# A change to a kernel

A Trainium2 kernel in raw Bass. Each change is traced through the code before it is run; then its result is given, and at the end why.

## The inputs

From the reference program:

~~~python
D_MODEL = 1024
BATCH = 1
SEQ = 256
DEPTH = 1
DEC_BATCH = 1
DEC_SEQ = 1024
PAST_LEN = 128
GRID_W = 64
Q_BLOCK = 128
ROPE_THETA = 10000.0
NORM_EPS = 1e-6
GQA_HEADS = 8
GQA_KV_HEADS = 2
GQA_HEAD_DIM = 64
MLA_HEADS = 8
MLA_Q_RANK = 256
MLA_KV_RANK = 128
MLA_NOPE_DIM = 64
MLA_ROPE_DIM = 32
MLA_V_DIM = 64
GQA_WIDTH = GQA_HEADS * GQA_HEAD_DIM
MLA_WIDTH = MLA_HEADS * MLA_V_DIM
MIX_WIDTH = GQA_WIDTH + MLA_WIDTH
IN_SPLITS = (GQA_WIDTH, GQA_KV_HEADS * GQA_HEAD_DIM, GQA_KV_HEADS * GQA_HEAD_DIM, MLA_Q_RANK, MLA_KV_RANK, MLA_ROPE_DIM)
IN_WIDTH = sum(IN_SPLITS)
D_FF = -(-8 * D_MODEL // (3 * 256)) * 256
kernel_name = 'hymba_gqa_mla_deepnorm_adaln_encoder'
_drawn_inputs = setup_inputs
def setup_inputs(seed: int = 0) -> dict:
    key = jax.random.key(seed)
    ks = jax.random.split(key, 24)
    beta = (8.0 * DEPTH) ** -0.25
    def dense(k, shape, fan_in, mult=1.0):
        return jax.random.normal(k, shape, jnp.float32) * (fan_in ** -0.5) * mult
    def gain(k, n):
        return 1.0 + 0.1 * jax.random.normal(k, (DEPTH, n), jnp.float32)
    def bias(k, n):
        return 0.02 * jax.random.normal(k, (DEPTH, n), jnp.float32)
    return {
        'x_prompt': jax.random.normal(ks[0], (BATCH, SEQ, D_MODEL), jnp.float32),
        'x_sample': jax.random.normal(ks[1], (DEC_BATCH, DEC_SEQ, D_MODEL), jnp.float32),
        'c_prompt': jax.random.normal(ks[2], (BATCH, D_MODEL), jnp.float32),
        'c_sample': jax.random.normal(ks[3], (DEC_BATCH, D_MODEL), jnp.float32),
        'w_ada': dense(ks[4], (DEPTH, D_MODEL, 6 * D_MODEL), D_MODEL, 0.5),
        'b_ada': bias(ks[5], 6 * D_MODEL),
        'w_in': dense(ks[6], (DEPTH, D_MODEL, IN_WIDTH), D_MODEL),
        'gqa_q_norm': gain(ks[7], GQA_HEAD_DIM),
        'gqa_k_norm': gain(ks[8], GQA_HEAD_DIM),
        'mla_q_norm': gain(ks[9], MLA_Q_RANK),
        'w_uq': dense(ks[10], (DEPTH, MLA_Q_RANK, MLA_HEADS * (MLA_NOPE_DIM + MLA_ROPE_DIM)), MLA_Q_RANK),
        'mla_kv_norm': gain(ks[11], MLA_KV_RANK),
        'w_ukv': dense(ks[12], (DEPTH, MLA_KV_RANK, MLA_HEADS * (MLA_NOPE_DIM + MLA_V_DIM)), MLA_KV_RANK),
        'grp_norm_a': gain(ks[13], GQA_WIDTH),
        'grp_norm_b': gain(ks[14], MLA_WIDTH),
        'w_out': dense(ks[15], (DEPTH, MIX_WIDTH, D_MODEL), MIX_WIDTH, beta),
        'ln1_g': gain(ks[16], D_MODEL),
        'ln1_b': bias(ks[17], D_MODEL),
        'w_gate': dense(ks[18], (DEPTH, D_MODEL, D_FF), D_MODEL),
        'w_up': dense(ks[19], (DEPTH, D_MODEL, D_FF), D_MODEL),
        'w_down': dense(ks[20], (DEPTH, D_FF, D_MODEL), D_FF, beta),
        'ln2_g': gain(ks[21], D_MODEL),
        'ln2_b': bias(ks[22], D_MODEL),
    }
def setup_inputs(seed=0):
    import zlib
    import numpy as np
    out = dict(_drawn_inputs(seed))
    spreads = {}
    factors = {'b_ada': 3.548,
     'gqa_q_norm': 8.0,
     'gqa_k_norm': 8.0,
     'mla_q_norm': 8.0,
     'mla_kv_norm': 4.025,
     'grp_norm_a': 5.232,
     'grp_norm_b': 5.749,
     'ln1_b': 2.883,
     'ln2_b': 2.851}
    for name, (base, spread) in spreads.items():
        noise = np.random.default_rng([zlib.crc32(name.encode()), seed]).standard_normal(out[name].shape)
        drawn = base * np.exp(spread * noise) if base else spread * noise
        out[name] = __import__('jax').numpy.asarray(drawn.astype(out[name].dtype))
    for name, factor in factors.items():
        out[name] = (out[name] * factor).astype(out[name].dtype)
    return out
~~~

## The kernel

This version passes the check below. Parts that the changes do not touch are left out, as marked.

~~~python
import concourse.bass as bass
from concourse import mybir
from contextlib import ExitStack
F32 = mybir.dt.float32
F32R = mybir.dt.float32r
ALU = mybir.AluOpType
ACT = mybir.ActivationFunctionType
AX = mybir.AxisListType
P = 128
D = 1024
KT = D // P
S_PROMPT, S_SAMPLE = 256, 1024
TOK = S_PROMPT + S_SAMPLE
NT = TOK // P
NTP = S_PROMPT // P
EPS = 1e-6
HA, KVA, DA = 8, 2, 64
HM, NOPE, ROPE, VD = 8, 64, 32, 64
DM = NOPE + ROPE
RQ, RKV = 256, 128
# ... lines 21 to 24 left out
C_KR = C_KVL + RKV
W_IN = C_KR + ROPE
BANKS_H = [(0, 384), (384, 768), (768, W_IN)]
# ... lines 28 to 31 left out
def rows(ap, n=P):
    return ap.rearrange("(t p) m -> p t m", p=n)
class Link:
    def __init__(self, eng, sem, start=0):
        self.eng, self.sem, self.n = eng, sem, start
    def __call__(self, ins):
        self.n += 1
        ins.then_inc(self.sem, 1)
        self.eng.wait_ge(self.sem, self.n)
class Kernel:
    def __init__(self, nc, ctx, ins, outs):
        self.nc, self.ctx = nc, ctx
        self.i, self.o = ins, outs
        self.sems, self.first = ctx, []
    def sem(self, name):
        found = self.sems.enter_context(self.nc.semaphore(name))
# ... lines 48 to 53 stand in the diff
        return self.nc.dram_tensor(name, shape, F32, kind="Internal").ap()
def encoder_layer(nc, ins, outs):
    ctx = ExitStack()
    with ctx:
        k = Kernel(nc, ctx, ins, outs)
        k.bank = [ctx.enter_context(nc.psum_tensor(f"pair{b}", [P, 2, 512], F32)) for b in range(4)]
        k.ident = k.sb(ctx, "ident", [P, P])
# ... lines 61 to 64 left out
        parts = lambda name, shape: [k.dram(f"{name}_{s}_rows", shape) for s in ("hi", "lo")]
        k.qa_t = parts("qa_t", [HA * DA, TOK])
        k.ka_t = parts("ka_t", [KVA * DA, TOK])
        k.va = parts("va", [TOK, KVA * DA])
        k.qm_t = parts("qm_t", [HM * DM, TOK])
        k.kn_t = parts("kn_t", [HM * NOPE, TOK])
        k.kr_t = parts("kr_t", [ROPE, TOK])
        k.vm = parts("vm", [TOK, HM * VD])
        k.o = k.dram("o", [TOK, D])
        k.x1 = k.dram("x1", [TOK, D])
# ... lines 75 to 99 stand in the diff
                first_sems.close()
                k.u2 = [k.sb(k.u2_memory, f"u2_{s}", [P, KT, TOK], F32R, side="right") for s in ("hi", "lo")]
                columns = k.wo[0][:, :, :].rearrange("p j (s h m c) -> p h s m j c", s=2, h=2, m=2)
                k.wgu = [columns[:, h, :, :, :, :] for h in range(2)]
                w_out_lo_memory.close()
                k.raw_gu = k.sb(weights, "gate_up_raw", [P, 2, KT, P])
                k.raw_d = k.sb(weights, "down_raw", [P, D])
                k.wd = [k.sb(weights, f"down_{s}", [P, 2, D], F32R) for s in ("hi", "lo")]
                k.sg = k.sb(weights, "silu_gate", [P, 512])
                k.hf = k.sb(weights, "hidden_f32", [P, 512])
                k.gu_in, k.down_in, k.gu_hi, k.gu_lo = (k.sem(n) for n in ("gu_in", "down_in", "gu_hi", "gu_lo"))
# ... lines 111 to 116 stand in the diff
    if t < NTP:
        return k.i["x_prompt"][0, t * P:(t + 1) * P, :]
    return k.i["x_sample"][0, (t - NTP) * P:(t - NTP + 1) * P, :]
# ... lines 120 to 123 left out
def modulation(k, stage, block):
    nc = k.nc
    WIDE = 2 * D
    right = lambda name, shape: k.sb(stage, name, shape, side="right")
    wa = right("w_ada_first", [P, KT, WIDE])
# ... lines 129 to 135 stand in the diff
    mod_tr = k.sem("mod_tr")
    hi_done, lo_done = k.sem("w_hi_done"), k.sem("w_lo_done")
# ... lines 138 to 144 stand in the diff
    k.wada = k.i["w_ada"][0].rearrange("(p j) n -> p j n", j=KT)
    def load_w_ada(sp):
# ... lines 147 to 160 left out
    def add_bias(dve):
        dve.wait_ge(b_in, 16 * 4)
        dve.wait_ge(mod_done, KT)
        dve.tensor_tensor(mrow[:, :], bank(k, 5), bias[:, :], ALU.add).then_inc(mod_sum, 1)
    def split_hi(act, m):
        raw, hi = pieces[m][1:3]
        act.wait_ge(raw_in[m % 4], 16 * (m // 4 + 1))
        act.activation(hi, raw, ACT.Copy).then_inc(hi_done, 1)
    def split_lo(dve, m):
        raw, hi, lo = pieces[m][1:4]
# ... lines 171 to 174 left out
    def _(sp):
        for s, c in enumerate(("c_prompt", "c_sample")):
            with nc.allow_non_contiguous_dma(reason="two short vectors"):
                sp.dma_start(c_t[:, :, s:s + 1], k.i[c][0:1, :].rearrange("a (p j) -> p j a", j=KT)).then_inc(c_in, 16)
    @block.gpsimd
    def _(pool):
# ... lines 181 to 183 left out
        pool.dma_start(k.ident[:, :], k.i["ident"]).then_inc(ident_in, 16)
        for m, (src, raw, hi, lo) in enumerate(pieces):
            pool.wait_ge(mod_done, max(m + 1, AHEAD) if m < KT else KT)
            if m >= 4:
                pool.wait_ge(raw_in[m % 4], 16 * (m // 4))
            if m == len(pieces) - 1:
                pool.wait_ge(lo_done, 1)
            pool.dma_start(raw, src).then_inc(raw_in[m % 4], 16)
        pool.wait_ge(ident_in, 16)
    @block.scalar
    def _(act):
# ... lines 195 to 197 left out
        act.wait_ge(c_in, 32)
        act.wait_ge(c_zero, 1)
        act.activation(k.silu_c[:, :, 0:2], c_t[:, :, :], ACT.Silu).then_inc(c_ready, 1)
def projections(k, stage, block):
    nc = k.nc
    early = lambda name, shape: k.sb(k.early, name, shape)
    xt = early("x_tile", [P, 2, D])
    stats = early("x_stats", [P, 2, 12])
    mv = early("x_mean_var", [P, 2, 2])
    std = early("x_std", [P, 2, 1])
    xh = early("x_hat", [P, 2, D])
    modt = early("mod_in_t", [P, 2, 2, KT])
# ... lines 210 to 213 left out
    sb = lambda name, shape, dt=F32: k.sb(stage, name, shape, dt)
    uf = sb("u_t", [P, KT, P])
    u = [sb(f"u_{s}", [P, 2, KT, P], F32R) for s in ("hi", "lo")]
# ... lines 217 to 225 left out
    lath = [sb(f"latents_t_{s}", [P, 3, P], F32R) for s in ("hi", "lo")]
    qms = sb("q_mla", [P, 2, HM * DM])
    mrot = sb("q_mla_rotated", [P, HM, ROPE])
    kvs = sb("kv_mla", [P, 2, 2, HM * NOPE])
    q_tr, q_trh = sb("qa_tr", [P, 4, P]), sb("qa_tr_hi", [P, 4, P], F32R)
    k_tr, k_trh = sb("ka_tr", [P, 2, P]), sb("ka_tr_hi", [P, 2, P], F32R)
    qm_tr, qm_trh = sb("qm_tr", [DM, HM, P]), sb("qm_tr_hi", [DM, HM, P], F32R)
# ... lines 233 to 238 stand in the diff
        return (xt[0:DM, 0, :].rearrange("p (h c) -> p h c", h=HM), xt[0:DM, 1, :].rearrange("p (h c) -> p h c", h=HM).bitcast(F32R),
                xh[:, 0, 0:512].rearrange("p (h c) -> p h c", h=4), xh[:, 0, 512:].rearrange("p (h c) -> p h c", h=4).bitcast(F32R))
# ... lines 241 to 243 left out
    t_ready, t_free = k.sem("pj_t_ready"), k.sem("pj_t_free")
    uf_ready, u_hi, u_ready = k.sem("uf_ready"), k.sem("pj_u_hi"), k.sem("pj_u_ready")
    h_ready, h_free = k.sem("h_ready"), k.sem("h_free")
    qm_ready, qm_free, kv_ready, kv_free = (k.sem(n) for n in ("qm_ready", "qm_free", "kv_ready", "kv_free"))
# ... lines 248 to 251 left out
    out_v, out_q, out_k, out_qm, out_kn, out_vm = (k.sem(n) for n in ("out_va", "out_qa", "out_ka", "out_qm", "out_kn", "out_vm"))
    va_hi, q_hi, k_hi, qm_hi, kn_hi, vm_hi = (k.sem(n) for n in ("va_hi_done", "qa_hi_done", "ka_hi_done", "qm_hi_done", "kn_hi_done", "vm_hi_done"))
    va_lo, q_lo, k_lo, qm_lo, kn_lo, vm_lo = (k.sem(n) for n in ("va_lo_done", "qa_lo_done", "ka_lo_done", "qm_lo_done", "kn_lo_done", "vm_lo_done"))
# ... lines 255 to 257 left out
    def after_modulation(eng):
        eng.wait_ge(k.lo_done, k.pieces)
    def groups(n):
        return ([0, 1] if n < NT else []) + ([2, 3, 4] if 0 <= n - 3 < NT else []) + ([5, 6, 7] if 0 <= n - 4 < NT else [])
    TURNS = range(NT + 5)
# ... lines 263 to 268 stand in the diff
            sp.dma_start(xt[:, t, :], xrow(k, t)).then_inc(x_in[t], 16)
        k.load_w_ada(sp)
        sp.dma_start(tab[:, :, :], rows(k.i["rope"])).then_inc(tabs_in, 16)
        sp.dma_start(inv_n[:, :], k.i["inv_n"].partition_broadcast(P)).then_inc(tabs_in, 16)
        for m, g in enumerate(("gqa_q_norm", "gqa_k_norm")):
            sp.dma_start(gain_qk[:, m, :], k.i[g][0, :].partition_broadcast(P)).then_inc(tabs_in, 16)
        sp.dma_start(gain_lat[:, 0:RQ], k.i["mla_q_norm"][0, :].partition_broadcast(P)).then_inc(tabs_in, 16)
        sp.dma_start(gain_lat[:, RQ:], k.i["mla_kv_norm"][0, :].partition_broadcast(P)).then_inc(tabs_in, 16)
# ... lines 277 to 280 left out
        for n in TURNS:
            if n + 3 < NT:
                load_x(n + 3)
            def store(dst, src, done):
                for d, x in zip(dst, src):
                    sp.dma_start(d, x).then_inc(done, 16)
            t = n - 2
            if 0 <= t < NT:
                sp.wait_ge(va_lo, t + 1)
                store([d[tcols(t), :] for d in k.va], [x[:, :].bitcast(F32) for x in va_s], out_v)
            t = n - 4
            if 0 <= t < NT:
                sp.wait_ge(q_lo, t + 1)
                store([rows(d)[:, :, tcols(t)] for d in k.qa_t], [q_trh[:, :, :].bitcast(F32), q_tr[:, :, :]], out_q)
# ... lines 295 to 300 stand in the diff
                q, qh, kn, knh = mla_tr(t)
                store([rows(d, DM)[:, :, tcols(t)] for d in k.qm_t], [qh.bitcast(F32), q], out_qm)
                sp.wait_ge(kn_lo, t + 1)
                store([rows(d)[:, :, tcols(t)] for d in k.kn_t], [knh.bitcast(F32), kn], out_kn)
            t = n - 4
# ... lines 306 to 314 stand in the diff
            m = number[n, g]
            if m >= 2:
                pe.wait_ge(t_free, m - 1)
            for q, src in enumerate(blocks):
                mm = pe.transpose(bank(k, m % 2)[0:cols_of(src), q * P:(q + 1) * P], src, k.ident[:, :])
            mm.then_inc(t_ready, 1)
        def h_bank(t, b):
            lo, hi = BANKS_H[b]
            if t >= 1:
                pe.wait_ge(h_free, 3 * (t - 1) + b + 1)
# ... lines 325 to 328 left out
            mm.then_inc(h_ready, 1)
        def h_first():
            for j in range(KT):
                pe.wait_ge(k.lo_done, j + 1)
                for b, (lo, hi) in enumerate(BANKS_H):
                    mm = three(pe, bank(k, 2 + b)[:, 0:hi - lo], [u[0][:, 0, j, :], u[1][:, 0, j, :]],
                               [w[:, j, lo:hi] for w in k.win], j == 0, j == KT - 1)
                    if j == KT - 1:
                        mm.then_inc(h_ready, 1)
        pe.wait_ge(k.ident_in, 16)
        for n in TURNS:
# ... lines 340 to 365 left out
            if 0 <= b < NT:
                pe.wait_ge(lath_ready, b + 1)
                for half in range(2):
                    if b >= 1:
                        pe.wait_ge(kv_free, 2 * (b - 1) + half + 1)
# ... lines 371 to 374 left out
                    mm.then_inc(qm_ready, 1)
# ... lines 376 to 388 left out
    def _(act):
# ... lines 390 to 392 left out
        def root_x(t):
            act.wait_ge(var_ready, t + 1)
            act.activation(std[:, t % 2, :], mv[:, t % 2, 1:2], ACT.Sqrt, bias=k.eps[:, 0:1]).then_inc(std_ready, 1)
        def h_copy(t, m):
            lo, hi = BANKS_H[m]
            act.wait_ge(h_ready, 3 * t + m + 1)
# ... lines 399 to 402 left out
            act.activation(hs[:, t % 2, lo:hi], bank(k, 2 + m)[:, 0:hi - lo], ACT.Copy).then_inc(h_free, 1)
# ... lines 404 to 408 left out
        for n in TURNS:
            a, b, c = n - 1, n - 3, n - 4
            if n < NT:
# ... lines 412 to 416 left out
                for g in range(2):
                    src = take(n, g)
# ... lines 419 to 424 left out
                    mm.then_inc(t_free, 1)
# ... lines 426 to 428 left out
            if n < NT:
                act.wait_ge(t_free, number[n, 1] + 1)
                if n >= 2:
                    act.wait_ge(h_ready, 3 * (n - 1))
# ... lines 433 to 440 left out
            if 0 <= n - 5 < NT:
                act.wait_ge(t_free, number[n - 1, 7] + 1)
# ... lines 443 to 459 left out
            if 0 <= b < NT:
                src = take(n, 2)
# ... lines 462 to 466 left out
            if 0 <= b < NT:
                src = take(n, 3)
# ... lines 469 to 471 left out
                src = take(n, 4)
# ... lines 473 to 488 left out
            if 0 <= c < NT:
# ... lines 490 to 492 left out
                for g in range(2):
                    src = take(n, 5 + g)
                    act.activation(q_out[:, 4 * g:4 * g + 4, :], src[0:DM, :].rearrange("p (q c) -> p q c", c=P), ACT.Copy).then_inc(t_free, 1)
                src = take(n, 7)
# ... lines 497 to 533 left out
    def _(dve):
        link = Link(dve, dv)
# ... lines 536 to 543 left out
        def moments(t):
# ... lines 545 to 547 left out
            dve.bn_aggr(mv[:, t % 2, :], stats[:, t % 2, :]).then_inc(var_ready, 1)
# ... lines 549 to 560 left out
        def x_hat(t):
# ... lines 562 to 566 left out
            dve.tensor_scalar(xh[:, t % 2, :], xt[:, t % 2, :], mv[:, t % 2, 0:1], std[:, t % 2, :], ALU.subtract, ALU.mult).then_inc(xhat_ready, 1)
        def mla_rope(t):
# ... lines 569 to 572 left out
            rope(x, x, tab[:, pos, 64:80], tab[:, pos, 80:96], HM, ROPE // 2, mrot[:, :, :]).then_inc(qm_roped, 1)
# ... lines 574 to 582 left out
        def split_latents(t):
            dve.wait_ge(t_free, number[t + 3, 2] + 1)
# ... lines 585 to 588 left out
        def norms(t):
# ... lines 590 to 596 left out
            dve.scalar_tensor_tensor(lat[:, t % 2, RQ:], h[:, C_KVL:C_KR], rn[:, heads + 1:heads + 2], gain_lat[:, RQ:], ALU.mult, ALU.mult).then_inc(lat_ready, 1)
# ... lines 598 to 611 left out
        def gqa_low(t):
            dve.wait_ge(q_hi, t + 1)
            low(q_tr[:, :, :], q_trh[:, :, :]).then_inc(q_lo, 1)
            dve.wait_ge(k_hi, t + 1)
            link(low(k_tr[:, 0, :], k_trh[:, 0, :]))
            low(k_tr[0:ROPE, 1, :], k_trh[0:ROPE, 1, :]).then_inc(k_lo, 1)
# ... lines 618 to 661 left out
def cols_of(src):
    n = 1
    for s in src.shape[1:]:
        n *= s
    return n
def attention(k, stage, block):
# ... lines 668 to 687 stand in the diff
    FIRST, HALF = 2 * D, 2 * D
    late_w = nc.alloc_sbuf_tensor_at("w_ada_late", [P, KT, HALF], F32, offset=k.wo_at)
# ... lines 690 to 694 left out
    for half, (g0, u0) in enumerate(((0, 2), (3, 5))):
        for j in range(KT):
# ... lines 697 to 703 stand in the diff
    m_tr, m_row, m_in = k.sem("max_tr"), k.sem("max_row"), k.sem("max_in")
    o_free, ot_ready, ot_free = k.sem("o_free"), k.sem("ot_ready"), k.sem("ot_free")
# ... lines 706 to 710 left out
    gqa = lambda g: g < HA
# ... lines 712 to 718 left out
    def arrived(n, loads):
        return 16 * sum(loads(i) for i in range(n % RING, n + 1, RING) if i > 0)
    S_BANKS = [k.bank[0], k.bank[1]]
    A_PAIR, O_PAIR = k.bank[2], k.bank[3]
    ITEMS, EARLY = UNITS, 3
# ... lines 724 to 729 stand in the diff
        h, i = (g + 1, EARLY + u) if u < ROWS_AT else (g + 2, u - ROWS_AT)
        return (h, i) if h < H else None
    uses = [("item", 0, i) for i in range(ITEMS)] + [("rows", 0)] + [("item", 1, i) for i in range(EARLY)]
    for g in range(H):
        for u in range(UNITS):
            if u == ROWS_AT and g + 1 < H:
                uses.append(("rows", g + 1))
# ... lines 737 to 759 left out
    def use_before(eng, m):
        before = m - 3 if m < ITEMS else m - 1
        if before >= 0:
            eng.wait_ge(a_free, before + 1)
    def load(eng, g):
        s = g % RING
        if g >= RING:
# ... lines 767 to 778 stand in the diff
        s = n % RING
        if n >= RING:
# ... lines 781 to 816 stand in the diff
                    sp.wait_ge(a_free, late_use(half) + 1)
                    for q in range(4):
                        at = FIRST + HALF * half + 512 * q
                        sp.dma_start(k.mod[:, at:at + 512], late_row[32 * q:32 * q + 2, half, :]).then_inc(late_out, 16)
        sp.wait_ge(late_out, 16 * 8)
    @block.gpsimd
    def _(pool):
        def store(g):
            tiles = slice(0, NT)
            if g == H - 1:
                pool.wait_ge(a_free, prompt_use() + 1)
                pool.dma_start(rows(k.o)[:, 0:NTP, g * VD:], on[:, g % 2, 0:NTP, :]).then_inc(o_first, 16)
                tiles = slice(NTP, NT)
            pool.wait_ge(a_free, out_use(g) + 1)
            pool.dma_start(rows(k.o)[:, tiles, g * VD:(g + 1) * VD], on[:, g % 2, tiles, :]).then_inc(o_out[g % 2], 16)
        def load_w_out(j):
# ... lines 833 to 841 stand in the diff
            if s < RING - 1:
                link(ins)
        ins.then_inc(ones, 1)
        load(pool, 1)
        load(pool, 2)
        with nc.allow_non_contiguous_dma(reason="columns of gains, once"):
            for m, name in enumerate(("grp_norm_a", "grp_norm_b")):
                pool.dma_start(gain[:, 4 * m:4 * m + 4], k.i[name][0, :].rearrange("(j p) -> p j", p=P)).then_inc(gain_in, 16)
        link(pool.memset(late_bias[:, :, :], 0.0))
        for q in range(4):
            for half in range(2):
                at = FIRST + HALF * half + 512 * q
                pool.dma_start(late_bias[32 * q:32 * q + 2, half, :], k.i["b_ada"][0, at:at + 512].partition_broadcast(2)).then_inc(late_b_in, 16)
# ... lines 855 to 864 left out
    def _(pe):
        def scores(g, u):
            c = g * UNITS + u
            if u == 0:
                if g == 0:
                    pe.wait_ge(first_in[1], 32)
                pe.wait_ge(m_in, 16 * (g + 1))
                pe.wait_ge(ones, 1 + min(max(g - HA + 1, 0), RING))
# ... lines 873 to 875 left out
            s, n = g % RING, kv(g) % RING
            if u == 0:
                jobs = [(out[:, 0, m * 256:(m + 1) * 256], m * P, slice(0, S_PROMPT)) for m in range(NTP)]
            else:
                key = S_PROMPT + (u - 1) * P
                jobs = [(out[:, m, :], key, slice(S_PROMPT + m * 512, S_PROMPT + (m + 1) * 512)) for m in range(2)]
# ... lines 882 to 896 stand in the diff
                    pe.wait_ge(first_in[2], 32)
                else:
                    pe.wait_ge(v_in[kv(g) % RING], arrived(kv(g), lambda n: 2))
# ... lines 900 to 904 left out
            if u == 0:
                jobs = [(O_PAIR[0:VD + 1, 0, 0:256], m, slice(m * 256, (m + 1) * 256), m == 0, m == NTP - 1) for m in range(NTP)]
            else:
                jobs = [(O_PAIR[0:VD + 1, m, :], NTP + u - 1, slice(m * 512, (m + 1) * 512), u == 1, u == UNITS - 1) for m in range(2)]
            for dst, t, q, first, last in jobs:
                v = [x[:, s, t, 0:VD + 1] for x in vs]
                mm = three(pe, dst, v, [x[:, c % PS, q] for x in ph], first, last)
# ... lines 912 to 917 stand in the diff
                    pe.wait_ge(first_in[0], 64)
                else:
                    pe.wait_ge(q_in[g % RING], arrived(g, lambda h: 3 if gqa(h) else 2))
                if kv(g) > 0:
                    pe.wait_ge(k_in[kv(g) % RING], arrived(kv(g), lambda n: 3 if n < KVA else 4))
            s, n = g % RING, kv(g) % RING
            w = P if gqa(g) else DM
            if i < ITEMS - 1:
                q = slice(S_PROMPT + i * P, S_PROMPT + (i + 1) * P)
                jobs = [(a_pair(m)[:, c, :], q, slice(S_PROMPT + c * 512, S_PROMPT + (c + 1) * 512)) for c in range(2)]
# ... lines 928 to 934 stand in the diff
            use_before(pe, m)
            pe.transpose(A_PAIR[0:NT, 0, 0:P], mcol[:, :], k.ident[:, :]).then_inc(a_ready, 1)
# ... lines 937 to 986 left out
    def _(act):
        def exp(g, u):
# ... lines 989 to 994 left out
            src = S_BANKS[c % 2][:, :, :].rearrange("p a b -> p (a b)")[:, 0:w]
            act.activation(pf[:, c % PS, 0:w], src, ACT.Exp, scale=scale).then_inc(e_done, 1)
# ... lines 997 to 1000 left out
        def take_outputs(g, part):
            act.wait_ge(pv_done, g * UNITS + (1 if part == 0 else UNITS))
            if part == 0:
                if g >= 2:
                    act.wait_ge(a_ready, out_use(g - 2) + 1)
                act.activation(oc[:, g % 2, 0:S_PROMPT], O_PAIR[0:VD + 1, 0, 0:S_PROMPT], ACT.Copy).then_inc(o_free, 1)
            else:
                for m in range(2):
                    act.activation(oc[:, g % 2, S_PROMPT + m * 512:S_PROMPT + (m + 1) * 512], O_PAIR[0:VD + 1, m, :], ACT.Copy).then_inc(o_free, 1)
        def w_out_hi(j):
# ... lines 1011 to 1013 left out
            act.activation(k.wo[0][:, j, :], wo_raw[:, :], ACT.Copy, scale=gain[:, j:j + 1]).then_inc(wo_hi, 1)
        def load_late(half, j):
            if half == 1:
# ... lines 1017 to 1022 stand in the diff
                if (g, u) in LATE_LOADS:
                    load_late(*LATE_LOADS[g, u])
# ... lines 1025 to 1034 left out
    def _(dve):
# ... lines 1036 to 1040 left out
        def maximum(g, i):
# ... lines 1042 to 1045 left out
            if i < ITEMS - 1:
                dve.reduce_max(mcol[:, NTP + i:NTP + i + 1], a_pair(m)[:, :, :].rearrange("p a b -> p (a b)"), AX.X).then_inc(a_free, 1)
            else:
                dve.reduce_max(mcol[:, 0:NTP], a_pair(m)[:, 0, :].rearrange("p (a b) -> p a b", a=NTP), AX.X).then_inc(a_free, 1)
        def max_row(g):
# ... lines 1051 to 1053 left out
            dve.tensor_scalar(mrow[:, :], A_PAIR[0:NT, 0, 0:P], -1.0, None, ALU.mult).then_inc(m_row, 1)
            dve.wait_ge(m_row, g + 1)
            dve.engine_nop().then_inc(a_free, 1)
        link = Link(dve, rec_done)
# ... lines 1058 to 1071 left out
        def w_out_low(j):
            dve.wait_ge(wo_hi, j + 1)
            dve.scalar_tensor_tensor(k.wo[1][:, j, :], wo_raw[:, :], gain[:, j:j + 1], k.wo[0][:, j, :], ALU.mult, ALU.subtract).then_inc(wo_lo, 1)
# ... lines 1075 to 1099 left out
                    w_out_low(g - HA)
        p_low(H - 1, UNITS - 1)
# ... lines 1102 to 1108 stand in the diff
        for m in range(2):
            if t + m > 0:
                act.wait_ge(k.squared, 2 * t + m)
            act.activation(junk[:, :], k.ot[:, t % 3, m * 512:(m + 1) * 512], ACT.Square, accum_out=k.grp_sums[:, t % 3, m:m + 1]).then_inc(k.squared, 1)
    k.squares = squares
def output(k, block):
    nc = k.nc
# ... lines 1116 to 1131 stand in the diff
    tabs_in, g1_in, modp = k.sem("oc_tabs_in"), k.sem("oc_gate_in"), k.sem("oc_mod_plus_one")
    x_in = [k.sem(f"oc_x_in{s}") for s in range(2)]
    ss_ready, ss_inverted, on_ready = k.sem("ss_ready"), k.sem("ss_inverted"), k.sem("on_ready")
    mt_tr, mt_hi, mt_lo = k.sem("mt_tr"), k.sem("mt_hi"), k.sem("mt_lo")
# ... lines 1136 to 1143 left out
    def _(sp):
# ... lines 1145 to 1154 left out
        with nc.allow_non_contiguous_dma(reason="columns of the modulation, once"):
            for s in range(2):
                for m, part in enumerate((4, 3)):
                    sp.dma_start(modt[:, s, m, :], k.mod[s, part * D:(part + 1) * D].rearrange("(j p) -> p j", p=P)).then_inc(tabs_in, 16)
        def load_gate(s):
            sp.dma_start(g1[:, :], k.mod[s, 2 * D:3 * D].partition_broadcast(P)).then_inc(g1_in, 16)
        load_x(0)
        load_gate(0)
        for m, g in enumerate(("ln1_g", "ln1_b")):
            sp.dma_start(ln1[:, m, :], k.i[g][0, :].partition_broadcast(P)).then_inc(tabs_in, 16)
# ... lines 1165 to 1167 left out
        for n in TURNS:
# ... lines 1169 to 1182 left out
            if n == NT - 1:
                sp.wait_ge(mt_tr, 2 * NT)
                for m, name in enumerate(("w_gate", "w_up")):
                    sp.dma_start(first_gu[:, m, :, :], rows(k.i[name][0])[:, :, 0:P]).then_inc(k.gu_in, 16)
# ... lines 1187 to 1189 left out
    def _(pe):
        def mix_t(t):
# ... lines 1192 to 1194 left out
            for m in range(2):
                if t >= 1:
                    pe.wait_ge(mt_lo, 2 * (t - 1) + m + 1)
# ... lines 1198 to 1206 left out
        def mix(t):
            pe.wait_ge(mt_lo, 2 * (t + 1))
# ... lines 1209 to 1213 left out
        def first_mix():
# ... lines 1215 to 1218 left out
            pe.wait_ge(mt_lo, 2)
# ... lines 1220 to 1232 left out
        def second_mix():
            pe.wait_ge(mt_lo, 4)
# ... lines 1235 to 1248 left out
    def _(act):
# ... lines 1250 to 1257 left out
        def mix_hi(t):
            for m in range(2):
# ... lines 1260 to 1262 left out
                act.activation(mt[0][:, t % 2, 4 * m:4 * m + 4, :], bank(k, m).rearrange("p (q c) -> p q c", c=P), ACT.Copy).then_inc(mt_hi, 1)
# ... lines 1264 to 1309 left out
    def _(dve):
        link = Link(dve, dv)
# ... lines 1312 to 1381 left out
def channel(k, stage, block):
    nc = k.nc
    sb = lambda name, shape, dt=F32: k.sb(stage, name, shape, dt)
    sumf = sb("sum_f", [P, NT, D])
    raw_gu, raw_d, wgu, wd, sg, hf = k.raw_gu, k.raw_d, k.wgu, k.wd, k.sg, k.hf
    hid = [sb(f"hidden_{s}", [P, TOK], F32R) for s in ("hi", "lo")]
# ... lines 1388 to 1391 left out
    std = sb("std_e", [P, NT])
    k.u2_memory.close()
    right = lambda name, shape: k.sb(k.u2_memory, name, shape, side="right")
    FREED = slice(2 * P, TOK)
# ... lines 1396 to 1398 left out
    junk = late[:, NT + 2, FREED]
# ... lines 1400 to 1402 left out
    gu_ready, silu_done, h_ready, hid_hi, hid_lo = (k.sem(n) for n in ("gu_ready", "silu_done", "ff_h", "hid_hi", "hid_lo"))
# ... lines 1404 to 1472 left out
        def down(f, t, slot, place=None):
# ... lines 1474 to 1630 left out
    def _(dve):
# ... lines 1632 to 1675 left out
        def add(f, t, place=None):
            place = t if place is None else place
            dve.wait_ge(dn_ready, NT * (f - 1) + place + 1)
            src = k.bank[2 + t % 2][:, :, :].rearrange("p a b -> p (a b)")
# ... lines 1680 to 1782 left out
def _tables():
    import numpy as np
    row = np.repeat(np.arange(1024 // 64, dtype=np.float32), 64)
    col = np.tile(np.arange(64, dtype=np.float32), 1024 // 64)
    parts = []
# ... lines 1788 to 1807 left out
~~~

## The check

Each version is built for the chip and then run in the instruction-level simulator with its race detector on. The run must end, and the outputs must be finite and agree with the reference within bounds. A version can fail by a data race, a semaphore race, a deadlock, NaN or inf, wrong values, a read of memory that it has not written, or a refusal by the build. The simulator fills memory that was never written with NaN and refuses most reads of bytes that still belong to an earlier tile. The race detector takes semaphore waits and drains, with what follows from them, as order. Queue order serves between TensorE's matmuls and transposes, except in the row-tile case below; on another engine it does not order a compute instruction's write after an earlier compute instruction's read, whatever the distance. It also counts as data races, when nothing orders them, two engines on one PSUM bank and 32-partition quadrant, reads included; two matmuls from different row tiles of one tiling mode into one bank and quadrant; and two Pool instructions in which different Q7 cores both read or both write the same 16 partitions, the cores being counted from each operand's start partition. A wait on an engine's compute instruction covers its earlier compute instructions. Most reads of SBUF or PSUM bytes last written under another tensor's name are refused, padding included.

## Change 1, to the kernel above

~~~diff
--- before.py
+++ after.py
@@ -48,6 +48,8 @@
         if self.sems is not self.ctx:
             self.first.append(found)
         return found
+    def kept_sem(self, name):
+        return self.ctx.enter_context(self.nc.semaphore(name))
     def sb(self, stage, name, shape, dt=F32, side=None):
         return stage.enter_context(self.nc.sbuf_tensor(name, shape, dt, side=side))
     def dram(self, name, shape):
@@ -75,25 +77,23 @@
         k.o_prompt = lambda t: outs["y_prompt"][0, t * P:(t + 1) * P, :]
         k.o_sample = lambda t: outs["y_sample"][0, t * P:(t + 1) * P, :]
         first_sems = ctx.enter_context(ExitStack())
-        k.sems = first_sems
-        with ExitStack() as weights:
-            k.win = [k.sb(weights, f"w_in_{s}", [P, KT, W_IN], F32R) for s in ("hi", "lo")]
-            k.wuq = [k.sb(weights, f"w_uq_{s}", [P, RQ // P, HM * DM], F32R) for s in ("hi", "lo")]
-            k.wukv = [k.sb(weights, f"w_ukv_{s}", [P, HM * (NOPE + VD)], F32R) for s in ("hi", "lo")]
-            with nc.Block() as block, ExitStack() as early:
+        with nc.Block() as block:
+            head_slots(k)
+            k.sems = first_sems
+            with ExitStack() as weights, ExitStack() as early:
+                k.win = [k.sb(weights, f"w_in_{s}", [P, KT, W_IN], F32R) for s in ("hi", "lo")]
+                k.wuq = [k.sb(weights, f"w_uq_{s}", [P, RQ // P, HM * DM], F32R) for s in ("hi", "lo")]
+                k.wukv = [k.sb(weights, f"w_ukv_{s}", [P, HM * (NOPE + VD)], F32R) for s in ("hi", "lo")]
                 k.early = early
                 with ExitStack() as stage:
                     modulation(k, stage, block)
                 with ExitStack() as stage:
                     projections(k, stage, block)
-        k.sems = ctx
-        k.u2_memory = ctx.enter_context(ExitStack())
-        with ExitStack() as weights:
-            w_out_lo_memory = weights.enter_context(ExitStack())
-            k.wo_at = -(-nc.sbuf_base // 32) * 32
-            k.wo = [k.sb(weights, "w_out_hi", [P, KT, D], F32R), k.sb(w_out_lo_memory, "w_out_lo", [P, KT, D], F32R)]
-            with nc.Block() as block:
-                k.qk_at = -(-nc.sbuf_base // 32) * 32
+            k.sems = ctx
+            k.u2_memory = ctx.enter_context(ExitStack())
+            with ExitStack() as weights:
+                w_out_lo_memory = weights.enter_context(ExitStack())
+                k.wo = [k.sb(weights, "w_out_hi", [P, KT, D], F32R), k.sb(w_out_lo_memory, "w_out_lo", [P, KT, D], F32R)]
                 o_tiles(k)
                 with ExitStack() as stage:
                     attention(k, stage, block)
@@ -111,6 +111,23 @@
                 output(k, block)
                 with ExitStack() as stage:
                     channel(k, stage, block)
+QK_RING = 3
+def head_slots(k):
+    nc = k.nc
+    k.wo_at = -(-nc.sbuf_base // 32) * 32
+    k.qk_at = k.wo_at + 2 * KT * D * 4
+    names = ("q_a", "q_b", "k_a", "k_b")
+    slot = [[nc.alloc_sbuf_tensor_at(f"{n}{s}", [P, TOK], F32R, offset=k.qk_at + (4 * s + m) * TOK * 4) for m, n in enumerate(names)]
+            for s in range(QK_RING)]
+    k.qs, k.ks = ([[slot[s][m + h] for s in range(QK_RING)] for h in range(2)] for m in (0, 2))
+    k.first_in = [k.sem(f"first_{n}_in") for n in ("approx", "exact", "values")]
+def load_first_head(k, eng):
+    (q_hi, q_lo), (k_hi, k_lo) = ((x[0:DA, :] for x in parts) for parts in (k.qa_t, k.ka_t))
+    (qa, qb), (ka, kb) = ((x[0] for x in parts) for parts in (k.qs, k.ks))
+    first = [(qa[0:DA, :], q_hi), (qa[DA:P, :], q_lo), (ka[0:DA, :], k_hi), (ka[DA:P, :], k_hi)]
+    for jobs, done in ((first, k.first_in[0]), ([(qb[0:DA, :], q_hi), (kb[0:DA, :], k_lo)], k.first_in[1])):
+        for dst, src in jobs:
+            eng.dma_start(dst.bitcast(F32), src).then_inc(done, 16)
 def bank(k, n):
     return k.bank[n // 2][:, n % 2, :]
 def xrow(k, t):
@@ -129,7 +146,7 @@
     c_t = right("c_t", [P, KT, 2])
     bias = right("b_ada_rows", [P, 512])
     mrow = right("mod_chunk", [P, 512])
-    c_in, ident_in = k.sem("c_in"), k.sem("ident_in")
+    c_in, ident_in = k.sem("c_in"), k.kept_sem("ident_in")
     wa_in = [k.sem(f"wa_in{j}") for j in range(KT)]
     b_zero, b_in = k.sem("b_ada_zero"), k.sem("b_ada_in")
     c_zero, c_ready, mod_done, mod_sum = k.sem("c_zero"), k.sem("c_ready"), k.sem("mod_done"), k.sem("mod_sum")
@@ -138,7 +155,7 @@
     pieces = [(rows(k.i["w_in"][0])[:, j, :], wa[:, j, 0:W_IN], k.win[0][:, j, :], k.win[1][:, j, :]) for j in range(KT)]
     pieces += [(rows(k.i["w_uq"][0])[:, j, :], wa[:, j, W_IN:W_IN + HM * DM], k.wuq[0][:, j, :], k.wuq[1][:, j, :]) for j in range(RQ // P)]
     pieces += [(k.i["w_ukv"][0], wa[:, 0, 0:HM * (NOPE + VD)], k.wukv[0][:, :], k.wukv[1][:, :])]
-    raw_in = [k.sem(f"raw_in{m}") for m in range(4)]
+    raw_in = [k.kept_sem(f"raw_in{m}") for m in range(4)]
     AHEAD = KT - 2
     k.lo_done, k.pieces = lo_done, len(pieces)
     k.ident_in, k.eps_ready = ident_in, k.sem("eps_ready")
@@ -233,6 +250,7 @@
     kn_tr, kn_trh = sb("kn_tr", [P, 4, P]), sb("kn_tr_hi", [P, 4, P], F32R)
     va_s = [sb(f"va_{s}", [P, KVA * DA], F32R) for s in ("hi", "lo")]
     vm_s = [sb(f"vm_{s}", [P, HM * VD], F32R) for s in ("hi", "lo")]
+    k.max_at = -(-nc.sbuf_base // 32) * 32
     def mla_tr(t):
         if t < NT - 1:
             return qm_tr[:, :, :], qm_trh[:, :, :], kn_tr[:, :, :], kn_trh[:, :, :]
@@ -263,6 +281,12 @@
     DVE_LOWS = 2
     order = [(n, g) for n in TURNS for g in groups(n)]
     number = {ng: m for m, ng in enumerate(order)}
+    def all_stored(eng):
+        for done in (out_v, out_q, out_qm, out_kn, out_vm):
+            eng.wait_ge(done, 32 * NT)
+        eng.wait_ge(out_k, 64 * NT)
+    k.all_stored = all_stored
+    k.h_free, k.t_free, k.kv_free, k.transposed = h_free, t_free, kv_free, len(order)
     @block.sync
     def _(sp):
         for t in range(2):
@@ -295,6 +319,12 @@
                 sp.wait_ge(k_lo, t + 1)
                 store([d[:, tcols(t)] for d in k.ka_t], [k_trh[:, 0, :].bitcast(F32), k_tr[:, 0, :]], out_k)
                 store([d[:, tcols(t)] for d in k.kr_t], [k_trh[0:ROPE, 1, :].bitcast(F32), k_tr[0:ROPE, 1, :]], out_k)
+            if t == NT - 1:
+                sp.wait_ge(h_ready, len(BANKS_H) * NT)
+                sp.wait_ge(qm_ready, 2 * NT)
+                sp.wait_ge(out_q, 32 * NT)
+                sp.wait_ge(out_k, 64 * NT)
+                load_first_head(k, sp)
             t = n - 5
             if 0 <= t < NT:
                 sp.wait_ge(qm_lo, t + 1)
@@ -306,9 +336,7 @@
             if 0 <= t < NT:
                 sp.wait_ge(vm_lo, t + 1)
                 store([d[tcols(t), :] for d in k.vm], [x[:, :].bitcast(F32) for x in vm_s], out_vm)
-        for done in (out_v, out_q, out_qm, out_kn, out_vm):
-            sp.wait_ge(done, 32 * NT)
-        sp.wait_ge(out_k, 64 * NT)
+        all_stored(sp)
     @block.tensor
     def _(pe):
         def transposes(n, g, blocks):
@@ -668,20 +696,20 @@
     nc = k.nc
     sb = lambda name, shape, dt=F32: k.sb(stage, name, shape, dt)
     H = HA + HM
-    RING = 3
+    RING = QK_RING
     UNITS = 1 + S_SAMPLE // P
     PS = 3
     LAG = 2
-    qs = [sb(f"q_{s}", [P, RING, TOK], F32R) for s in ("a", "b")]
-    ks = [sb(f"k_{s}", [P, RING, TOK], F32R) for s in ("a", "b")]
+    qs, ks = k.qs, k.ks
+    sb("qk_slots", [P, RING, 4, TOK])
     VC = VD + 2
     vs = [sb(f"v_{s}", [P, RING, NT, VC], F32R) for s in ("hi", "lo")]
     pf = sb("p_f32", [P, PS, 1024])
     ph = [sb(f"p_{s}", [P, PS, 1024], F32R) for s in ("hi", "lo")]
-    mcol = sb("max_col", [P, NT])
-    mrow = sb("neg_max_row", [NT, P], F32R)
     oc = sb("o_t", [VD + 1, 2, TOK])
     rec = sb("recip_sum", [P, NT])
+    mcol = nc.alloc_sbuf_tensor_at("max_col", [P, NT], F32, offset=k.max_at)
+    mrow = nc.alloc_sbuf_tensor_at("neg_max_row", [NT, P], F32R, offset=k.max_at + 64)
     on = sb("o_head", [P, 2, NT, VD])
     wo_raw = sb("w_out_raw", [P, D])
     gain = sb("grp_gain", [P, KT])
@@ -697,7 +725,7 @@
             c = g0 * 9 + u0 + 3 * j
             LATE_LOADS[c // 9, c % 9] = (half, j)
     q_in, k_in, v_in = ([k.sem(f"{n}{s}") for s in range(RING)] for n in ("q_in", "k_in", "v_in"))
-    first_in = [k.sem(f"first_{n}_in") for n in ("approx", "exact", "values")]
+    first_in = k.first_in
     ones, pool_link = k.sem("ones_rows"), k.sem("at_pool_link")
     s_ready, e_done, p_hi, p_lo, pv_done = (k.sem(n) for n in ("s_ready", "exp_done", "p_hi_ready", "p_lo_ready", "pv_done"))
     a_ready, a_free = k.sem("approx_ready"), k.sem("approx_free")
@@ -724,6 +752,7 @@
     ROWS_AT = UNITS - EARLY
     OUT_AT = [5] * (H - 1) + [3]
     FIRST_AT = 4
+    CLEAR_AT = 4
     W_OUT_AT = [7] * (H - 1) + [5]
     k.units = H * UNITS
     def beside(g, u):
@@ -767,12 +796,12 @@
             eng.wait_ge(s_ready, UNITS * (g - RING + 1))
         if gqa(g):
             hi, lo = (x[g * DA:(g + 1) * DA, :] for x in k.qa_t)
-            jobs = [(qs[0][0:DA], hi), (qs[0][DA:P], lo), (qs[1][0:DA], hi)]
+            jobs = [(qs[0][s][0:DA, :], hi), (qs[0][s][DA:P, :], lo), (qs[1][s][0:DA, :], hi)]
         else:
             h = g - HA
-            jobs = [(q[0:DM], x[h * DM:(h + 1) * DM, :]) for q, x in zip(qs, k.qm_t)]
+            jobs = [(q[s][0:DM, :], x[h * DM:(h + 1) * DM, :]) for q, x in zip(qs, k.qm_t)]
         for dst, src in jobs:
-            eng.dma_start(dst[:, s, :].bitcast(F32), src).then_inc(q_in[s], 16)
+            eng.dma_start(dst.bitcast(F32), src).then_inc(q_in[s], 16)
         n = kv(g)
         if g != first_head(n):
             return
@@ -781,36 +810,30 @@
             eng.wait_ge(s_ready, UNITS * (last_head(n - RING) + 1))
         if gqa(g):
             hi, lo = (x[n * DA:(n + 1) * DA, :] for x in k.ka_t)
-            jobs = [(ks[0][0:DA], hi), (ks[0][DA:P], hi), (ks[1][0:DA], lo)]
+            jobs = [(ks[0][s][0:DA, :], hi), (ks[0][s][DA:P, :], hi), (ks[1][s][0:DA, :], lo)]
             values = [x[:, n * VD:(n + 1) * VD] for x in k.va]
         else:
             if g < HA + RING:
-                eng.memset(ks[0][DM:DM + 1, s, :].bitcast(F32), 1.0).then_inc(ones, 1)
-            jobs = [(x[0:NOPE], n_t[h * NOPE:(h + 1) * NOPE, :]) for x, n_t in zip(ks, k.kn_t)]
-            jobs += [(x[NOPE:DM], r_t) for x, r_t in zip(ks, k.kr_t)]
+                eng.memset(ks[0][s][DM:DM + 1, :].bitcast(F32), 1.0).then_inc(ones, 1)
+            jobs = [(x[s][0:NOPE, :], n_t[h * NOPE:(h + 1) * NOPE, :]) for x, n_t in zip(ks, k.kn_t)]
+            jobs += [(x[s][NOPE:DM, :], r_t) for x, r_t in zip(ks, k.kr_t)]
             values = [x[:, h * VD:(h + 1) * VD] for x in k.vm]
         for dst, src in jobs:
-            eng.dma_start(dst[:, s, :].bitcast(F32), src).then_inc(k_in[s], 16)
+            eng.dma_start(dst.bitcast(F32), src).then_inc(k_in[s], 16)
         if n >= RING:
             eng.wait_ge(pv_done, UNITS * (last_head(n - RING) + 1))
         for dst, src in zip(vs, values):
             eng.dma_start(dst[:, s, :, 0:VD].bitcast(F32), rows(src)).then_inc(v_in[s], 16)
-    def load_first(eng):
-        (q_hi, q_lo), (k_hi, k_lo) = ((x[0:DA, :] for x in parts) for parts in (k.qa_t, k.ka_t))
-        first = [(qs[0][0:DA], q_hi), (qs[0][DA:P], q_lo), (ks[0][0:DA], k_hi), (ks[0][DA:P], k_hi)]
-        for jobs, done in ((first, first_in[0]), ([(qs[1][0:DA], q_hi), (ks[1][0:DA], k_lo)], first_in[1])):
-            for dst, src in jobs:
-                eng.dma_start(dst[:, 0, :].bitcast(F32), src).then_inc(done, 16)
-        for dst, src in zip(vs, k.va):
-            eng.dma_start(dst[:, 0, :, 0:VD].bitcast(F32), rows(src[:, 0:VD])).then_inc(first_in[2], 16)
     @block.sync
     def _(sp):
-        load_first(sp)
-        for done in k.first:
-            sp.sem_clear(done)
+        for dst, src in zip(vs, k.va):
+            sp.dma_start(dst[:, 0, :, 0:VD].bitcast(F32), rows(src[:, 0:VD])).then_inc(first_in[2], 16)
         for g in range(H):
             sp.wait_ge(m_row, g + 1)
-            row = qs[1][DA:DA + 1, g % RING, :] if gqa(g) else qs[0][DM:DM + 1, g % RING, :]
+            if g == CLEAR_AT:
+                for done in k.first:
+                    sp.sem_clear(done)
+            row = qs[1][g % RING][DA:DA + 1, :] if gqa(g) else qs[0][g % RING][DM:DM + 1, :]
             sp.dma_start(row.bitcast(F32), mrow[:, :].bitcast(F32)).then_inc(m_in, 16)
             for (late_g, _), half in LATE_AT.items():
                 if late_g == g:
@@ -833,9 +856,10 @@
             if j >= 1:
                 pool.wait_ge(wo_lo, j)
             pool.dma_start(wo_raw[:, :], rows(k.i["w_out"][0])[:, j, :]).then_inc(wo_in, 16)
+        k.all_stored(pool)
         link = Link(pool, pool_link)
         for s in range(KVA):
-            link(pool.memset(ks[1][DA:DA + 1, s, :].bitcast(F32), 1.0))
+            link(pool.memset(ks[1][s][DA:DA + 1, :].bitcast(F32), 1.0))
         for s in range(RING):
             link(pool.memset(vs[0][:, s, :, VD:VC].bitcast(F32), 1.0))
             ins = pool.memset(vs[1][:, s, :, VD:VC].bitcast(F32), 0.0)
@@ -882,15 +906,17 @@
             for dst, key, q in jobs:
                 kk = slice(key, key + P)
                 if gqa(g):
-                    pe.matmul(dst, ks[0][:, n, kk], qs[0][:, s, q], start=True, stop=False)
-                    mm = pe.matmul(dst, ks[1][0:DA + 1, n, kk], qs[1][0:DA + 1, s, q], start=False, stop=True)
+                    pe.matmul(dst, ks[0][n][:, kk], qs[0][s][:, q], start=True, stop=False)
+                    mm = pe.matmul(dst, ks[1][n][0:DA + 1, kk], qs[1][s][0:DA + 1, q], start=False, stop=True)
                 else:
-                    pe.matmul(dst, ks[0][0:DM + 1, n, kk], qs[0][0:DM + 1, s, q], start=True, stop=False)
-                    pe.matmul(dst, ks[1][0:DM, n, kk], qs[0][0:DM, s, q], start=False, stop=False)
-                    mm = pe.matmul(dst, ks[0][0:DM, n, kk], qs[1][0:DM, s, q], start=False, stop=True)
+                    pe.matmul(dst, ks[0][n][0:DM + 1, kk], qs[0][s][0:DM + 1, q], start=True, stop=False)
+                    pe.matmul(dst, ks[1][n][0:DM, kk], qs[0][s][0:DM, q], start=False, stop=False)
+                    mm = pe.matmul(dst, ks[0][n][0:DM, kk], qs[1][s][0:DM, q], start=False, stop=True)
             mm.then_inc(s_ready, 1)
         def values(g, u):
             c = g * UNITS + u
+            if c == 0:
+                pe.wait_ge(k.kv_free, 2 * NT)
             pe.wait_ge(p_lo, c + 1)
             if u == 0:
                 if kv(g) == 0:
@@ -912,6 +938,10 @@
             mm.then_inc(pv_done, 1)
         def maxima(g, i):
             m = item_use(g, i)
+            if m == 0:
+                pe.wait_ge(k.h_free, len(BANKS_H) * NT)
+            if m == 1:
+                pe.wait_ge(k.t_free, k.transposed)
             use_before(pe, m)
             if i == 0:
                 if g == 0:
@@ -928,7 +958,7 @@
             else:
                 jobs = [(a_pair(m)[:, 0, c * 256:(c + 1) * 256], slice(c * P, (c + 1) * P), slice(0, S_PROMPT)) for c in range(NTP)]
             for dst, q, key in jobs:
-                mm = pe.matmul(dst, qs[0][0:w, s, q], ks[0][0:w, n, key], start=True, stop=True)
+                mm = pe.matmul(dst, qs[0][s][0:w, q], ks[0][n][0:w, key], start=True, stop=True)
             mm.then_inc(a_ready, 1)
         def max_rows(g):
             m = rows_use(g)
@@ -1017,6 +1047,7 @@
                 act.wait_ge(a_ready, late_use(0) + 1)
             at = FIRST + HALF * half
             act.dma_start(late_w[:, j, :], k.wada[:, j, at:at + HALF]).then_inc(late_in, 16)
+        k.all_stored(act)
         for g in range(H):
             for u in range(UNITS):
                 exp(g, u)
@@ -1102,7 +1133,7 @@
         k.normalise_last = lambda: normalise(H - 1)
 def o_tiles(k):
     at = lambda kb, name, shape: k.nc.alloc_sbuf_tensor_at(name, shape, F32, offset=k.qk_at + 1024 * kb)
-    junk = at(13, "squares_c", [P, 512])
+    junk = at(48, "squares_c", [P, 512])
     k.ot, k.o_in, k.squared = at(36, "o_tile", [P, 3, D]), [k.sem(f"oc_o_in{s}") for s in range(3)], k.sem("o_squared")
     def squares(act, t):
         act.wait_ge(k.o_in[t % 3], 16 * (t // 3 + 1))
@@ -1116,16 +1147,16 @@
     KB = 1024
     at = lambda kb, name, shape, dt=F32: nc.alloc_sbuf_tensor_at(name, shape, dt, offset=k.qk_at + kb)
     uf = at(0, "u2_f32", [P, KT, P])
-    modt = at(4 * KB, "mod_mid_t", [P, 2, 2, KT])
-    stats = at(4 * KB + 256, "stats_c", [P, 2, 12])
-    mv = at(4 * KB + 512, "mean_var_c", [P, 2, 2])
-    std = at(4 * KB + 768, "std_c", [P, 2, 1])
-    mt_hi = at(5 * KB, "mix_t_hi", [P, 2, KT, P], F32R)
-    r = at(15 * KB, "x_hat_c", [P, D])
-    mt_lo = at(20 * KB, "mix_t_lo", [P, 2, KT, P], F32R)
-    y = at(28 * KB, "y", [P, 2, D])
-    g1 = at(48 * KB, "gate_1", [P, D])
-    ln1 = at(52 * KB, "ln1_gain_bias", [P, 2, D])
+    modt = at(58 * KB, "mod_mid_t", [P, 2, 2, KT])
+    stats = at(58 * KB + 256, "stats_c", [P, 2, 12])
+    mv = at(58 * KB + 512, "mean_var_c", [P, 2, 2])
+    std = at(58 * KB + 768, "std_c", [P, 2, 1])
+    mt_hi = at(20 * KB, "mix_t_hi", [P, 2, KT, P], F32R)
+    r = at(4 * KB, "x_hat_c", [P, D])
+    mt_lo = at(28 * KB, "mix_t_lo", [P, 2, KT, P], F32R)
+    y = at(12 * KB, "y", [P, 2, D])
+    g1 = at(8 * KB, "gate_1", [P, D])
+    ln1 = at(50 * KB, "ln1_gain_bias", [P, 2, D])
     mt, ss, ot, o_in = [mt_hi, mt_lo], k.grp_sums, k.ot, k.o_in
     first_gu = at(36 * KB, "gate_up_first", [P, 2, KT, P])
     half_done = k.sem("mix_half_done")
~~~

### Trace

1. Hunks in order.
 - `kept_sem`: semaphores on `ctx`, outside `k.first`.
 - `encoder_layer`: two Blocks become one; `head_slots(k)` runs first, with `k.sems` still `ctx`.
 - `head_slots`, `load_first_head`: slots `q_a/q_b/k_a/k_b` for s = 0..2 at fixed offsets, and `first_in`.
 - `modulation`: `ident_in` and `raw_in` are kept.
 - `projections`: `k.max_at`, `all_stored`, exported semaphores, an early load on SP.
 - `attention`: slot indexing, `max_col`/`neg_max_row` at `max_at`, clears moved to g = 4, new waits on Pool, PE and ACT.
 - `o_tiles`, `output`: new offsets within the 60 KiB of slots.

2. Addresses, relative to `wo_at`. Each `w_out` half takes 8·1024·4 = 32768 bytes, so `qk_at` = 65536, where the two `k.wo` allocations end. One slot is 4·1280·4 = 20480 bytes; three are 61440. `sb("qk_slots", [P, RING, 4, TOK])` reserves the same 61440, so the later attention tensors keep clear of the slots.

3. Does the early load overwrite live weights? `W_IN` = 1184. The `w_in` halves take 37888 each and end at 75776; `w_uq` takes 2·6144 and ends at 88064; `w_ukv` ends at 96256. Slot 0 is 65536..86016, touching `w_in_lo` and both `w_uq` tensors only. SP waits `h_ready >= 3*NT` = 30 and `qm_ready >= 2*NT` = 20: every matmul reading those weights is done. PE itself waited on `lo_done`, so the ACT and DVE accesses that built the weights precede as well. The `x_tile` scratch of the last tile lies above 96256, outside slot 0. Closed by those two waits.

4. Does the early load read finished DRAM? `out_q` gets two DMAs per tile, 32·10 = 320; `out_k` gets four, 640. The waits `32 * NT` and `64 * NT` are full totals, which the Trainium skill's DMA page requires before data counts as landed. The load comes after the last tile's q and k stores in the same turn, n = 13.

5. Can SP stall the pipeline there? `qm_ready` for tile 9 is issued by PE at n = 12 (b = n − 3). The staging it may need then is released by stores made by SP at n = 12 or earlier. No printed dependency leads back to the stores postponed at n = 13. No cycle.

6. First loads against PE: four DMAs give `first_in[0]` 64, two give `first_in[1]` 32, two value loads give `first_in[2]` 32, matching the PE waits. Row DA of `q_b0` comes from the `m_in` DMA and row DA of `k_b0` from the Pool memset, so all rows 0..64 read are written under the slot names.

7. What replaces the old barrier on each engine? SP runs `all_stored(sp)` before loading `vs`. Pool runs `k.all_stored(pool)` before its memsets and `load(pool, 1)`. ACT runs it before `exp` and before the late loads into `wo_at`. Those six counts mean the last results have left, hence all their producers ended. DVE has no such wait: its `ph` writes follow ACT's `p_hi`, `rec` follows ACT's output copies, and its only early SBUF writes are `mcol` and `mrow`, taken in step 10.

8. PSUM hand-over. Transposes use banks 0 and 1, the h matmuls 2..4. `maxima` waits `h_free >= 30` at m = 0 and `t_free >= len(order)` at m = 1, one increment per numbered group. Are scores into pairs 0 and 1 before those? They need `m_in` for head 0, so all its maxima come first. `values` waits `kv_free >= 2*NT` before writing banks 6 and 7. The bank choice in `a_pair` and the latent matmuls' banks are left out; the waits fit rotation over pairs 0..2 with latents in 6 and 7.

9. Are the clears ordered? At g = 4 SP holds `m_row >= 5`. Rows for head 4 are issued by PE during head 3, after `values(0, 0)`, so PE passed its three projection waits. ACT passed `all_stored` before `exp(0, 0)`, on which those scores depend. Pool's `ones` increments come after its own `all_stored`, and PE waited on them. DVE is the sender of `m_row`. The incoming DMA counts were met by their consumers. Semaphores reused after `first_sems.close()` are used beyond `m_in` for g ≥ 4, issued by SP after the clears. Closed.

10. `mcol` (40 bytes) and `mrow` (512 bytes) at `max_at`. DVE writes `mcol` while the last projection stores may still be running. `max_at` is the base after the printed stage tensors, so those stay below it. Modulation's right-side tensors may share the bytes, but PE and DVE passed them before the first maximum. Could attention's own stack reach these bytes? Printed attention tensors: 126976 + 15840 (`vs`) + 12288 + 24576 + 10240 + rec 64 + 5120 + 4096 + 32, about 199230, plus late tiles whose allocation is left out. The printed projection tensors come to about 188000, with lines 210 to 213 and 217 to 225 (tables, `hs` remainder, gains, normalised q and k) left out. Neither total can be formed, so the overlap is neither shown nor excluded. This remains the weakest place.

11. Write order of `mcol`/`mrow`: `max_row` waits `m_row` and then sends `engine_nop` to free the pair; the `mrow` reuse waits are in unchanged or left-out lines.

12. Output offsets in KiB: uf 0..4, r 4..8, g1 8..12, y 12..20, mt_hi 20..28, mt_lo 28..36, ot 36..48, junk 48..50, ln1 50..58, modt and statistics 58..59. They are disjoint; `first_gu` at 36 shares with `ot` as it did.
 Are they freed in time? Slot 0 (0..20) holds head 15, slot 1 (20..40) head 13, slot 2 (40..60) head 14. In the old layout slot 0 held 0..5, 15..20, 30..35 and 45..50, so uf, r, y (28..36) and g1 (48..52) already needed head 15's end, and the new ones need the same. `ot` leaves slot 0 altogether and now needs heads 13 and 14; old tile 2 at 44..48 needed head 15. mt_hi and mt_lo move from slots 1 and 2 to slot 1. ln1 and modt move to slot 2; modt once needed slot 0. No tensor needs a later release than before, so the unprinted waits suffice if they covered the old bytes.

13. Operands: `qs[0][s][0:DM + 1, q]` is a two-dimensional F32R slice from partition 0, the same partitions as before; memset and DMA sides still use `bitcast(F32)`. Legal.

14. Weighing. Riskiest new access is the early load into slot 0 over live weights, closed by `sp.wait_ge(h_ready, len(BANKS_H) * NT)` and `sp.wait_ge(qm_ready, 2 * NT)`. The placement of `max_at` against attention's own tensors stays open on unseen lines; a collision there would be a race with a late tile or output tile. The printed lines show no fault, so a pass is forecast with moderate confidence.

Verdict before the run: it passes the check (chance of passing: 64 in 100).

### Result

The version passed the check. It also gave the right result on a Trainium2 chip.

## Why change 1 passed

A near version deadlocked:

~~~text
DeadlockException: Deadlock detected!
simulate(): machine quiescent with 5 timeline(s) still parked — deadlock:
  The program has branches, so an instruction said to be still to come may never run.
  Core 0: PL is stuck at I-3673 (DMACopy, kernel.py:824): it waits for descriptor-ring space: Sem125 is 0 and must be >= 32.
  Core 0: ACT is stuck at I-6981 (EventSemaphore, just before kernel.py:1024): s_ready (Sem191) is 70 and must be >= 71. PE I-5097 (Matmult, kernel.py:908) would add 1, but comes 6 instructions after I-5090, where PE is stuck; 73 more instructions would add to it.
[cut]
~~~

From that version to this one:

~~~diff
--- before.py
+++ after.py
@@ -49,4 +49,6 @@
             self.first.append(found)
         return found
+    def kept_sem(self, name):
+        return self.ctx.enter_context(self.nc.semaphore(name))
     def sb(self, stage, name, shape, dt=F32, side=None):
         return stage.enter_context(self.nc.sbuf_tensor(name, shape, dt, side=side))
@@ -145,5 +147,5 @@
     bias = right("b_ada_rows", [P, 512])
     mrow = right("mod_chunk", [P, 512])
-    c_in, ident_in = k.sem("c_in"), k.sem("ident_in")
+    c_in, ident_in = k.sem("c_in"), k.kept_sem("ident_in")
     wa_in = [k.sem(f"wa_in{j}") for j in range(KT)]
     b_zero, b_in = k.sem("b_ada_zero"), k.sem("b_ada_in")
@@ -154,5 +156,5 @@
     pieces += [(rows(k.i["w_uq"][0])[:, j, :], wa[:, j, W_IN:W_IN + HM * DM], k.wuq[0][:, j, :], k.wuq[1][:, j, :]) for j in range(RQ // P)]
     pieces += [(k.i["w_ukv"][0], wa[:, 0, 0:HM * (NOPE + VD)], k.wukv[0][:, :], k.wukv[1][:, :])]
-    raw_in = [k.sem(f"raw_in{m}") for m in range(4)]
+    raw_in = [k.kept_sem(f"raw_in{m}") for m in range(4)]
     AHEAD = KT - 2
     k.lo_done, k.pieces = lo_done, len(pieces)
~~~

The easiest place to break was the clearing of semaphores while Pool still issues DMAs. In the merged Block, SP runs `sp.sem_clear(done)` over `k.first` at `g == CLEAR_AT`, once `m_row` has reached 5. Pool's early DMAs raise `raw_in` and `ident_in`. Created with `k.sem` under `first_sems`, as in the near version, they enter `k.first` and are cleared.

That run stopped with Pool's I-3673, a DMACopy, waiting "for descriptor-ring space: Sem125 is 0 and must be >= 32". So a later Pool DMA waits on an earlier Pool DMA's completion count before reusing ring space. The rule is from the message; the Trainium skill gives the ring an SBUF carveout but not this wait. Sem125 is likely one of `raw_in`: eleven pieces bring its four members to 48, 48, 48 and 32, while `ident_in` reaches only 16. ACT's wait, `s_ready` at 70 of 71, is in head 7, after the clear; its link to Pool is likely but cut.

The only difference is `kept_sem`, which enters the semaphore on `self.ctx` and appends nothing to `self.first`, so the loop leaves those counts standing. The kernel before change 1 also cleared them, but at the start of a second Block; that this boundary protected it is likely, not run.

The trace in hindsight. The forecast was right. Step 1 noted `ident_in` and `raw_in` "are kept" but no step asked why, and step 14 named the early load riskiest; the danger the near run shows was missed. Step 9, "The incoming DMA counts were met by their consumers", is incomplete: Pool's ring-space wait is a further consumer, harmless here because those counts are kept. Step 10 is false: "The printed projection tensors come to about 188000"; 96,256 of weights, 16,672 of early tensors and 62,464 of stage tensors give about 175,400. Its doubt about `max_at` is settled for the checker by the pass; the chip result shows only right values there. Steps 5, 8, 10, 11 and 12 rested partly on left-out lines or guesses.

To carry over. When a change moves semaphore clears into a stretch where Pool still issues DMAs, check that no cleared semaphore is the completion count of an earlier Pool DMA, since a later one may wait on it for descriptor-ring space.
